# A change to a kernel

A Trainium2 kernel in raw Bass. Each change is traced through the code before it is run; then its result is given, and at the end why.

## The inputs

From the reference program:

~~~python
D_MODEL = 1024
BATCH = 1
SEQ = 1024
DEPTH = 1
MIX_WIDTH = D_MODEL
HEAD_DIM = 64
ATT_WIDTH = MIX_WIDTH // 2
ATT_HEADS = ATT_WIDTH // HEAD_DIM
IDX_HEADS = 4
IDX_DIM = HEAD_DIM
TOPK_MAX = 256
Q_BLOCK = 128
ROPE_THETA = 10000.0
INDEXER_SCALE = (IDX_HEADS ** -0.5) * (IDX_DIM ** -0.5)
SSD_WIDTH = MIX_WIDTH - ATT_WIDTH
SSD_HEAD_DIM = 64
SSD_HEADS = SSD_WIDTH // SSD_HEAD_DIM
SSD_GROUPS = 2
D_STATE = 64
CONV_WIDTH = 4
CONV_CH = SSD_WIDTH + 2 * SSD_GROUPS * D_STATE
CHUNK = 128
N_GROUPS_MOE = 4
EXPERTS_PER_GROUP = 4
N_EXPERTS = N_GROUPS_MOE * EXPERTS_PER_GROUP
TOP_K_IN_GROUP = 2
EXPERT_FF = 256
ALPHA = (2 * DEPTH) ** 0.25
BETA = (8 * DEPTH) ** -0.25
LN_EPS = 1e-5
IN_SPLIT_SIZES = (ATT_WIDTH, HEAD_DIM, HEAD_DIM, IDX_HEADS * IDX_DIM, IDX_DIM, IDX_HEADS, SSD_WIDTH, CONV_CH, SSD_HEADS)
IN_WIDTH = sum(IN_SPLIT_SIZES)
IN_SPLIT_POINTS = tuple(int(v) for v in np.cumsum(IN_SPLIT_SIZES)[:-1])
DEPTH_2 = 2
GRID_W = 64
NA_WIN_H = 8
NA_WIN_W = 16
def setup_inputs(seed=0):
    out = dict(first_inputs(seed))
    for name, value in second_inputs(seed + 1).items():
        if name != "x":
            out[name + "_2"] = value
    return out
def setup_inputs(seed=0):
    import zlib
    import numpy as np
    out = dict(_drawn_inputs(seed))
    spreads = {}
    factors = {'b_route_group': 5.802, 'b_route_expert': 5.144, 'swa_sink_2': 8.0, 'mla_q_norm_2': 2.681}
    for name, (base, spread) in spreads.items():
        noise = np.random.default_rng([zlib.crc32(name.encode()), seed]).standard_normal(out[name].shape)
        drawn = base * np.exp(spread * noise) if base else spread * noise
        out[name] = jnp.asarray(drawn.astype(out[name].dtype))
    for name, factor in factors.items():
        out[name] = (out[name] * factor).astype(out[name].dtype)
    return out
~~~

## The kernel

This version passes the check below. Parts that the changes do not touch are left out, as marked.

~~~python
from contextlib import ExitStack
import numpy as np
import concourse.bass as bass
from concourse import mybir
F32 = mybir.dt.float32
F32R = mybir.dt.float32r
U32 = mybir.dt.uint32
U16 = mybir.dt.uint16
I16 = mybir.dt.int16
BF16 = mybir.dt.bfloat16
ALU = mybir.AluOpType
ACT = mybir.ActivationFunctionType
AX = mybir.AxisListType
P = 128
S = 1024
D = 1024
T = S // P
KD = D // P
HALF = 512
BANK = 512
HEADS = 8
HD = 64
# ... lines 23 to 25 left out
SSD_HEADS = 8
# ... lines 27 to 39 left out
GRID_W = 64
GRID_H = S // GRID_W
NA_HEADS = 4
NA_H = 8
NA_W = 16
# ... lines 45 to 51 left out
QUERY_CHUNKS = (0, 1, 4, 5, 6)
# ... lines 53 to 60 left out
        self.before = None
# ... lines 62 to 73 left out
        self.book = book
        self.drain = drain
        self.names = names + (("moved",) if meanwhile else ())
        self.meanwhile = meanwhile
    def __enter__(self):
        book = self.book
# ... lines 80 to 84 left out
        block = self.opened.enter_context(nc.Block(no_gpsimd_drain=not self.drain))
        old = runs_of(book.before.sems) if book.before else []
        @block.sync
        def _(sp):
            for some in old:
                sp.sem_clear(some)
            for to, what in self.meanwhile:
                sp.dma_start(to, what).then_inc(self.sems[-1], 16)
        self.block = block
# ... lines 94 to 99 left out
            def _(sp):
                sp.wait_ge(self.sems[-1], 16 * len(self.meanwhile))
# ... lines 102 to 104 left out
        self.book.before = self
# ... lines 106 to 109 left out
    def step(self, ins):
        ins.then_inc(self.sem, 1)
        self.n += 1
        self.eng.wait_ge(self.sem, self.n)
def tile(t, size=P):
    return slice(t * size, (t + 1) * size)
def spread(ap, shape):
    return ap.unsqueeze(len(shape) - 1).broadcast_to(shape)
def turn(book, ps, ident, rows, turned, width, gain=None, meanwhile=()):
# ... lines 119 to 123 left out
        def _(pe):
            for g, (c, h) in enumerate(groups):
                if g >= 8:
                    if g % 2:
                        pe.wait_ge(by_dve, g // 2 - 3)
                    else:
                        pe.wait_ge(by_act, g // 2 - 3)
                for j in range(4):
                    t = 4 * h + j
                    last = nc.tensor.transpose(ps[:, g % 8, tile(j)], rows[:, t, tile(c)], ident[:, :])
                last.then_inc(full, 1)
        @block.scalar
        def _(act):
            for g, (c, h) in enumerate(groups):
                if g % 2 == 0:
                    act.wait_ge(full, g + 1)
                    out = turned[:, c, tile(h, HALF)]
                    if gain is None:
                        nc.scalar.activation(out, ps[:, g % 8, :], ACT.Copy).then_inc(by_act, 1)
                    else:
                        nc.scalar.activation(out, ps[:, g % 8, :], ACT.Copy, scale=gain[:, c:c + 1]).then_inc(by_act, 1)
        @block.vector
        def _(dve):
            for g, (c, h) in enumerate(groups):
                if g % 2 == 1:
                    dve.wait_ge(full, g + 1)
                    out = turned[:, c, tile(h, HALF)]
                    if gain is None:
                        nc.vector.tensor_copy(out, ps[:, g % 8, :]).then_inc(by_dve, 1)
                    else:
                        nc.vector.tensor_scalar(out, ps[:, g % 8, :], gain[:, c:c + 1], None,
                                                ALU.mult).then_inc(by_dve, 1)
def turn_split(book, ps, ident, rows, high, low, width, gain=None):
    nc = book.nc
    groups = [(c, h) for c in range(width // P) for h in range(2)]
    with Stage(book, "turned_full", "high_ready", "low_ready") as (block, full, high_ready, low_ready):
        @block.tensor
        def _(pe):
            for g, (c, h) in enumerate(groups):
                if g >= 8:
                    pe.wait_ge(low_ready, g - 7)
                for j in range(4):
                    last = nc.tensor.transpose(ps[:, g % 8, tile(j)], rows[:, 4 * h + j, tile(c)], ident[:, :])
                last.then_inc(full, 1)
        @block.scalar
        def _(act):
            for g, (c, h) in enumerate(groups):
                act.wait_ge(full, g + 1)
                out = high[:, c, tile(h, HALF)]
                if gain is None:
                    nc.scalar.activation(out, ps[:, g % 8, :], ACT.Copy).then_inc(high_ready, 1)
                else:
                    nc.scalar.activation(out, ps[:, g % 8, :], ACT.Copy, scale=gain[:, c:c + 1]).then_inc(high_ready, 1)
        @block.vector
        def _(dve):
            for g, (c, h) in enumerate(groups):
                dve.wait_ge(high_ready, g + 1)
                out = low[:, c, tile(h, HALF)]
                top = high[:, c, tile(h, HALF)].bitcast(F32)
                if gain is None:
                    nc.vector.tensor_tensor(out, ps[:, g % 8, :], top, ALU.subtract).then_inc(low_ready, 1)
                else:
                    nc.vector.scalar_tensor_tensor(out=out, in0=ps[:, g % 8, :], scalar=gain[:, c:c + 1], in1=top,
                                                   op0=ALU.mult, op1=ALU.subtract).then_inc(low_ready, 1)
def split_products(nc, out, pairs, halfway=None):
    terms = [t for lh, ll, rh, rl in pairs for t in ((lh, rh), (lh, rl), (ll, rh))]
# ... lines 190 to 192 left out
        last = nc.tensor.matmul(out, left, right, start=(n == 0), stop=(n == len(terms) - 1))
    return last
def keep_busy(nc, out, ident, turns):
    for _ in range(turns):
# ... lines 197 to 203 stand in the diff
    halves = [(pair["keys"] + BANK - 1) // BANK for pair in pairs]
    half_first = [sum(halves[:p]) for p in range(N)]
    chunks = [pair["keys"] // P for pair in pairs]
# ... lines 207 to 209 left out
    start = [widest - pair["keys"] for pair in pairs]
    sinks = [pair["sink"] for pair in pairs[:PLACES]]
# ... lines 212 to 218 left out
    with ExitStack() as ctx, Stage(
# ... lines 220 to 223 left out
        sb = lambda name, shape: ctx.enter_context(nc.sbuf_tensor(f"{name}{book.count}", shape, F32))
# ... lines 225 to 238 left out
            def _(sp):
                for to, what in transfers:
                    sp.dma_start(to, what).then_inc(loaded, 16)
# ... lines 242 to 298 left out
        def _(act):
            def exponential(p, i):
# ... lines 301 to 310 left out
                nc.scalar.activation(probs[:, p % 2, i, cols], logits[:, p % PLACES, i, cols], ACT.Exp, scale=scale,
                                     bias=less[:, p % 4, i:i + 1],
# ... lines 313 to 340 left out
        def _(dve):
# ... lines 342 to 375 left out
            def write(p):
# ... lines 377 to 382 left out
                nc.vector.tensor_tensor(pair["out"].rearrange("p (h d) -> p h d", d=HD),
                                        ps[:, 7, tile(p % 2)].rearrange("p (h d) -> p h d", d=HD),
                                        spread(over[:, p % 2, :], [P, 2, HD]), ALU.mult).then_inc(written, 1)
            if any(s is not None for s in sinks):
                for n, sink in enumerate(sinks):
                    nc.vector.tensor_scalar(logits[:, n, :, widest:widest + 1].rearrange("p i o -> p (i o)"), sink,
                                            1.0 / scale, None, ALU.mult)
# ... lines 390 to 393 left out
            maxima(1)
            for p in range(N):
# ... lines 396 to 401 stand in the diff
            write(N - 2)
            write(N - 1)
def attend_latent(book, ps, ident, q, k, v, mix, scale, meanwhile):
    nc = book.nc
    H, PAIRS = MLA_HEADS, MLA_HEADS // 2
    N = T * H
    with ExitStack() as ctx, Stage(
# ... lines 409 to 412 left out
        sb = lambda name, shape: ctx.enter_context(nc.sbuf_tensor(f"{name}{book.count}", shape, F32))
# ... lines 414 to 536 left out
                                   "turned_full", "first_cos", "cos_done", "sin_done", "rotated") as (block, *sems):
# ... lines 538 to 540 left out
        sb = lambda name, shape: ctx.enter_context(nc.sbuf_tensor(name, shape, F32))
# ... lines 542 to 546 left out
        def _(sp):
            for k in range(KD):
                sp.dma_start(wt[:, k, :, :], A["w_turned_index"][:, k]).then_inc(slab_in[k], 16)
                sp.dma_start(xt[:, k, :], A["xt"][tile(k), :]).then_inc(slab_in[k], 16)
            sp.dma_start(wr[:, :, :], A["w_rows_small"]).then_inc(w_rows_in, 16)
            for to, what in ((turner[:, :], A["turner64"]), (cos, halves(A["cos64"])), (sin, halves(A["sin64"]))):
                sp.dma_start(to, what).then_inc(tables_in, 16)
# ... lines 554 to 582 left out
        def _(pool):
            pool.wait_ge(tables_in, 48)
            for m in range(1, M):
                pool.wait_ge(kept, 2 * m + 2)
                nc.gpsimd.tensor_tensor(halves(by_cos[:, m, :]), halves(raw[:, INDEX_CHUNKS[m], :]), cos,
                                        ALU.mult).then_inc(cos_done, 1)
        @block.scalar
        def _(act):
            for m in range(M):
                for h in range(2):
                    act.wait_ge(full, 2 * m + h + 1)
                    nc.scalar.activation(raw[:, INDEX_CHUNKS[m], tile(h, HALF)], ps[:, 2 * m + h, :],
                                         ACT.Copy).then_inc(kept, 1)
            for t in range(T):
                act.wait_ge(small_full, t + 1)
                nc.scalar.activation(small[:, t, :], ps[:, 6 + t % 2, 0:SMALL], ACT.Copy).then_inc(small_read, 1)
# ... lines 599 to 617 left out
def choose_keys(book, ps, A, xt, raw, small, xbc, z, masks, moff, spare, turner, cos, sin, meanwhile):
# ... lines 619 to 637 left out
    with ExitStack() as ctx, Stage(book, "causal_in", "w_in0", "w_in1", "w_in2", "w_z_in", "edge_zero", "projected",
# ... lines 639 to 645 left out
        sb = lambda name, shape: ctx.enter_context(nc.sbuf_tensor(name, shape, F32))
# ... lines 647 to 684 left out
        def _(pool):
            nc.gpsimd.memset(xbc[:, :, 0:CONV - 1], 0.0).then_inc(edge_zero, 1)
            for n in range(ROTATED):
                pool.wait_ge(kept, kept_of[n])
                if n >= 1:
                    pool.wait_ge(rotated, n)
                nc.gpsimd.tensor_tensor(halves(by_cos), halves(raw[:, OTHER_CHUNKS[n], :]), cos,
                                        ALU.mult).then_inc(cos_done, 1)
# ... lines 693 to 741 left out
        def _(act):
# ... lines 743 to 748 left out
            def count(keys, edges, into):
                for n in range(NA):
                    width = score[ND + n].shape[1]
                    ins = nc.scalar.activation(over[:, n * S:n * S + width], keys[n], ACT.Sign,
                                               bias=edges[:, n:n + 1], accum_out=into[:, n:n + 1])
                chain.step(ins)
            def search(keys, edges, wanted, bits):
                for b in range(bits - 1, -1, -1):
                    count(keys, edges, signs)
                    for n in range(NA):
                        ins = nc.scalar.activation(taken[:, n:n + 1], signs[:, n:n + 1], ACT.Sign,
                                                   bias=wanted[:, n:n + 1])
                    chain.step(ins)
                    for n in range(NA):
                        ins = nc.scalar.activation(edges[:, n:n + 1], taken[:, n:n + 1], ACT.Identity,
                                                   bias=edges[:, n:n + 1], scale=-(2.0 ** (b - 1)))
# ... lines 765 to 786 left out
            for n in range(NA):
                ins = nc.scalar.activation(wanted_low[:, n:n + 1], signs[:, n:n + 1], ACT.Identity,
                                           bias=wanted_low[:, n:n + 1])
# ... lines 790 to 802 left out
        def _(dve):
# ... lines 804 to 902 left out
            for n, sc in enumerate(score):
# ... lines 904 to 922 left out
                                                          op0=ALU.is_le, op1=ALU.mult))
                chain.step(nc.vector.tensor_tensor(above, above, equal, ALU.add))
# ... lines 925 to 937 stand in the diff
        u3 = sb("u3", [P, T, H])
        adt = sb("adt", [P, T, H])
        cum = sb("cum", [P, T, H])
        less_cum = sb("less_cum", [P, T, H])
        grown = sb("grown", [P, T, H])
# ... lines 943 to 952 stand in the diff
                for g in range(T * 2):
                    t, part = divmod(g, 2)
                    if g >= 6:
                        pe.wait_ge(read, g - 5)
# ... lines 957 to 960 left out
                pe.wait_ge(adt_ready, 1)
                nc.tensor.matmul(ps[:, 6, 0:T * H], upto[:, :], adt[:, :, :].rearrange("p t h -> p (t h)"),
# ... lines 963 to 968 stand in the diff
                act.wait_ge(exp_x, 1)
                nc.scalar.activation(u1[:, :, :], u1[:, :, :], ACT.Exp, scale=-1.0).then_inc(exp_a, 1)
                act.wait_ge(one_more, 1)
                nc.scalar.activation(u3[:, :, :], u2[:, :, :], ACT.Ln).then_inc(logged, 1)
                for g in range(T * 2):
                    t, part = divmod(g, 2)
                    act.wait_ge(full, g + 1)
# ... lines 976 to 981 stand in the diff
                nc.scalar.activation(last_fade[:, :, :], u2[:, :, :], ACT.Exp).then_inc(fades, 1)
            @block.vector
            def _(dve):
                chain = Chain(dve, steps)
                over = bias[:, :].unsqueeze(1).broadcast_to([P, T, H])
                chain.step(nc.vector.tensor_tensor(dt[:, :, :], raw_dt, over, ALU.add))
                chain.step(nc.vector.tensor_scalar(u1[:, :, :], dt[:, :, :], -1.0, None, ALU.mult))
                nc.vector.tensor_tensor(u1[:, :, :], u1[:, :, :], dt[:, :, :], ALU.max).then_inc(exp_x, 1)
                dve.wait_ge(exp_a, 2)
                nc.vector.tensor_scalar(u2[:, :, :], u1[:, :, :], 1.0, None, ALU.add).then_inc(one_more, 1)
                dve.wait_ge(one_more, 1)
                dve.wait_ge(logged, 1)
# ... lines 994 to 1002 left out
                rate = a_log[:, :].unsqueeze(1).broadcast_to([P, T, H])
                chain.step(nc.vector.tensor_tensor(adt[:, :, :], dt[:, :, :], rate, ALU.mult))
                nc.vector.tensor_scalar(adt[:, :, :], adt[:, :, :], -1.0, None, ALU.mult).then_inc(adt_ready, 1)
                dve.wait_ge(cum_full, 2)
                cums = ps[:, 6, 0:T * H].rearrange("p (t h) -> p t h", t=T)
                lasts = ps[:, 7, 0:T * H].rearrange("p (t h) -> p t h", t=T)
                chain.step(nc.vector.tensor_copy(cum[:, :, :], cums))
# ... lines 1010 to 1023 stand in the diff
            xdec = sb("xdec", [P, 2, H * HD])
            state = sb("state", [P, G * HD])
            state_new = sb("state_new", [P, G * HD])
            fade_pair = sb("fade_pair", [P, T, G])
            skipped = sb("skipped", [P, 2, H * HD])
            yo = sb("yo", [P, H * HD])
            junk = sb("junk2_ssd", [P, 2, HALF])
# ... lines 1031 to 1044 stand in the diff
                    if c >= 1:
                        pe.wait_ge(pairs_ready, 2 * c)
                    for g in range(2):
                        half = slice(g * STATE, (g + 1) * STATE)
# ... lines 1049 to 1056 stand in the diff
                        inside(c + 1)
                    pe.wait_ge(x_ready, c + 1)
                    if c >= 1:
# ... lines 1060 to 1072 left out
                    pe.wait_ge(pairs_ready, 2 * c + 2)
                    for h in range(H):
                        last = nc.tensor.matmul(ps[:, 4, h * HD:(h + 1) * HD], pairs[:, c % 2, h, :],
                                                xdt[:, c % 2, h * HD:(h + 1) * HD], start=True, stop=True,
                                                skip_group_check=True)
                    last.then_inc(inner_full, 1)
# ... lines 1079 to 1082 left out
            def _(act):
                def square(c):
                    act.wait_ge(gated, c + 1)
# ... lines 1086 to 1089 left out
                for c in range(T):
                    act.wait_ge(spans_full, c + 1)
                    if c >= 1:
                        act.wait_ge(pairs_ready, 2 * c)
                    for h in range(H):
                        ins = nc.scalar.activation(spans[:, h, :], ps[:, h // 4, tile(h % 4)], ACT.Exp,
                                                   bias=less_cum[:, c, h:h + 1])
                    ins.then_inc(spans_ready, 1)
# ... lines 1098 to 1101 left out
                act.wait_ge(means, 1)
                nc.scalar.activation(root[:, :], ss[:, :], ACT.Sqrt).then_inc(roots, 1)
            @block.gpsimd
# ... lines 1105 to 1110 stand in the diff
                        .then_inc(decayed, 1)
                pool.wait_ge(decayed, 2)
                for c in range(T):
                    if c >= 2:
                        pool.wait_ge(inner_full, c - 1)
                        pool.wait_ge(y_ready, c - 1)
                    nc.gpsimd.tensor_tensor(heads(xdt[:, c % 2, :]), heads(xs[:, c, 0:HALF]),
                                            spread(dt[:, c, :], [P, H, HD]), ALU.mult).then_inc(pool_steps, 1)
                    pool.wait_ge(pool_steps, c + 1)
                    nc.gpsimd.tensor_tensor(heads(xdec[:, c % 2, :]), heads(xdt[:, c % 2, :]),
                                            spread(fade[:, c, :], [P, H, HD]), ALU.mult).then_inc(x_ready, 1)
                    nc.gpsimd.tensor_tensor(heads(skipped[:, c % 2, :]), heads(xs[:, c, 0:HALF]),
                                            spread(skip[:, :], [P, H, HD]), ALU.mult).then_inc(skip_ready, 1)
            @block.vector
            def _(dve):
# ... lines 1126 to 1136 stand in the diff
                    if c >= 2:
                        dve.wait_ge(inner_full, c - 1)
                    for g in range(2):
# ... lines 1140 to 1151 stand in the diff
                    if c == 0:
                        dve.wait_ge(decayed, 2)
                        nc.vector.tensor_copy(state[:, :], ps[:, 6, 0:256]).then_inc(state_ready, 1)
                    else:
                        dve.wait_ge(outer_full, c)
                        chain.step(nc.vector.tensor_tensor(heads(state_new[:, :]), heads(state[:, :]),
                                                           spread(fade_pair[:, c, :], [P, G, HD]), ALU.mult))
# ... lines 1159 to 1161 left out
                    dve.wait_ge(inner_full, c + 1)
# ... lines 1163 to 1174 left out
                    dve.wait_ge(y_ready, c + 1)
                    nc.vector.tensor_tensor(y, y, z[:, c, :], ALU.mult).then_inc(gated, 1)
                dve.wait_ge(gated, T)
# ... lines 1178 to 1187 stand in the diff
    with ExitStack() as ctx, Stage(book, "w_in2", "w_in3", "rows_in0", "rows_in1", "rows_in2",
                                   "rows_in3", "rows_in4", "rows_in5", "rows_in6", "rows_in7",
                                   "group_squares", "group_means", "group_roots", "grouped", "split_full",
                                   "split_high", "split_low", "route_in", "high_ready",
                                   "low_ready", "gained", "full", "read", "squares", "means", "roots", "dve_steps",
                                   "normed", "turned_full", "turned_read", "routed", "kept0", "kept1", "kept2", "kept3",
# ... lines 1194 to 1202 left out
        w_high = ctx.enter_context(nc.sbuf_tensor(f"w_high{book.count}", [P, KD, D], F32R))
        w_low = ctx.enter_context(nc.sbuf_tensor(f"w_low{book.count}", [P, KD, D], F32R))
# ... lines 1205 to 1207 left out
        ss, root = stats[:, 0, 0:T], stats[:, 1, 0:T]
# ... lines 1209 to 1414 left out
def mix_out_norm(book, ps, A, ident, high, low, rows, gain, shift, stats, logit):
    nc = book.nc
    W = logit.shape[2]
    units = [(h, slice(4 * q, 4 * q + 4)) for h in range(2) for q in range(2)]
    with ExitStack() as ctx, Stage(book, "w_in0", "w_in1", "w_in2", "w_in3", "rows_in0", "rows_in1", "rows_in2",
# ... lines 1420 to 1429 left out
        w_high = ctx.enter_context(nc.sbuf_tensor(f"w_high{book.count}", [P, KD, D], F32R))
        w_low = ctx.enter_context(nc.sbuf_tensor(f"w_low{book.count}", [P, KD, D], F32R))
        turned = ctx.enter_context(nc.sbuf_tensor("turned_tiles", [P, 2, KD, P], F32))
        w_route = ctx.enter_context(nc.sbuf_tensor("w_route", [P, KD, W], F32))
        bias = ctx.enter_context(nc.sbuf_tensor("b_route", [P, W], F32))
        bn = ctx.enter_context(nc.sbuf_tensor(f"bn{book.count}", [P, T, 2, 6], F32))
        mv = ctx.enter_context(nc.sbuf_tensor(f"mv{book.count}", [P, T, 2], F32))
        var, root = stats[:, 0, 0:T], stats[:, 1, 0:T]
# ... lines 1438 to 1605 left out
def route_one(book, A, logit, picked, weights, raw, meanwhile):
    nc = book.nc
    GR, PER = 4, 4
    with ExitStack() as ctx, Stage(book, "shifted", "exps", "dve_steps", "falling_ready", meanwhile=meanwhile) as (
            block, shifted, exps, steps, falling_ready):
        sb = lambda name, shape: ctx.enter_context(nc.sbuf_tensor(name, shape, F32))
# ... lines 1612 to 1620 left out
        both = sb("both", [P, T, PER])
        inner = sb("inner", [P, T, PER])
# ... lines 1623 to 1625 left out
        def _(sp):
            for e in range(RAW_SLOTS):
                sp.dma_start(raw[:, e, :], A["expert_units_1"][e]).then_inc(A["raw_in"][e], 16)
        @block.scalar
        def _(act):
            act.wait_ge(shifted, 1)
            nc.scalar.activation(b[:, :, :], b[:, :, :], ACT.Exp).then_inc(exps, 1)
            act.wait_ge(shifted, 2)
            nc.scalar.activation(second_w, second_w, ACT.Exp).then_inc(exps, 1)
        @block.gpsimd
        def _(pool):
            for j in range(4):
                nc.gpsimd.memset(falling[:, :, j], float(4 - j)).then_inc(falling_ready, 1)
# ... lines 1639 to 1678 left out
def place_tokens(book, ps, A, picked, ones, consts, slots, block_tokens, block_expert, block_slot, expert_ends):
    nc = book.nc
    E = EXPERTS
# ... lines 1682 to 1686 left out
        sb = lambda name, shape: ctx.enter_context(nc.sbuf_tensor(name, shape, F32))
        both = sb("both_picked", [P, E, T])
        inside = sb("inside_row", [P, E, T])
# ... lines 1690 to 1725 left out
        def _(pool):
            nc.gpsimd.memset(inside[:, :, 1:T], 1.0).then_inc(rows_ready, 1)
            nc.gpsimd.memset(inside[:, :, 0:1], 0.0).then_inc(rows_ready, 1)
# ... lines 1729 to 1791 left out
        sb = lambda name, shape, dt=F32: ctx.enter_context(nc.sbuf_tensor(name, shape, dt))
# ... lines 1793 to 1859 left out
                def step(b, half):
                    if there(b + 3):
                        gather(b + 3, 1 - half)
# ... lines 1863 to 1912 left out
                def step(b, half):
                    if there(b + 1):
                        up(b + 1, 1 - half, (0, 1))
                    turn_hid(b)
                    if there(b + 1):
                        up(b + 1, 1 - half, (2, 3))
                    if there(b + 2):
                        turn_rows(b + 2, half)
                    down(b, half)
# ... lines 1922 to 2057 left out
        var, root = stats[:, 0, 0:T], stats[:, 1, 0:T]
# ... lines 2059 to 2064 left out
        def _(sp):
            sp.dma_start(gain[:, :], gain_from).then_inc(gain_in, 16)
            sp.dma_start(shift[:, :], shift_from).then_inc(shift_in, 16)
            for t in range(T):
                if t in BY_DVE:
                    sp.wait_ge(shifted_dve, BY_DVE.index(t) + 1)
                else:
                    sp.wait_ge(shifted, by_pool.index(t) + 1)
                sp.dma_start(after[:, t, :], rows[:, t, :]).then_inc(stored, 16)
            sp.wait_ge(stored, 16 * T)
# ... lines 2075 to 2150 left out
def project_two(book, ps, A, layer, ident, high, low, qk, places, rows_out, scratch, band, sink, stats, summed, meanwhile):
# ... lines 2152 to 2168 left out
    raw = scratch[:, 4:8, :].rearrange("p (j a) b -> p j (a b)", j=2)
    PLACES = 6
    junk = scratch[:, 2:4, :]
    ss, root = stats[:, 0, 0:T], stats[:, 1, 0:T]
    mine = bass.ds(layer * P, P)
    with ExitStack() as ctx, Stage(book, "rows_in0", "rows_in1", "rows_in2", "rows_in3", "rows_in4", "rows_in5",
# ... lines 2175 to 2287 left out
        def _(act):
# ... lines 2289 to 2311 left out
            def keep(g):
# ... lines 2313 to 2315 left out
                if kind == "rows":
                    W = WIDTHS[m]
# ... lines 2318 to 2416 left out
    H = MLA_HEADS
# ... lines 2418 to 2432 left out
    root = stats[:, 1, 0:2 * T].rearrange("p (t n) -> p t n", n=2)
# ... lines 2434 to 2439 left out
        sb = lambda name, shape: ctx.enter_context(nc.sbuf_tensor(f"{name}{book.count}", shape, F32))
# ... lines 2441 to 2454 left out
        def _(sp):
            sp.dma_start(gain[:, :], A["latent_gain"][mine]).then_inc(gain_in, 16)
            sp.dma_start(wq[:, :, :], A["mla_w_uq"][mine]).then_inc(w_in, 16)
            sp.dma_start(wkv[:, :], A["mla_w_ukv"][mine]).then_inc(w_in, 16)
            sp.dma_start(turner[:, :], A["turner96"]).then_inc(tables_in, 16)
            sp.dma_start(cos[:, :], A["cos96"]).then_inc(tables_in, 16)
            sp.dma_start(sin[:, :], A["sin96"]).then_inc(tables_in, 16)
# ... lines 2462 to 2571 left out
        def _(pool):
            pool.wait_ge(tables_in, 48)
            for n, what in enumerate(turning):
                pool.wait_ge(read, place[what] + 1)
                if n >= 2:
                    pool.wait_ge(rotated, n - 1)
                nc.gpsimd.tensor_tensor(by_cos[0:MLA_D, n % 2, :], turned(n), cos[0:MLA_D, tile(what[1], HALF)],
                                        ALU.mult).then_inc(cos_done, 1)
# ... lines 2580 to 2637 left out
        sb = lambda name, shape, dt=F32: ctx.enter_context(nc.sbuf_tensor(f"{name}{book.count}", shape, dt))
# ... lines 2639 to 2649 left out
        def _(sp):
            for what, to in units:
                sp.dma_start(to, what).then_inc(units_in, 16)
            sp.wait_ge(units_in, 16 * len(units))
        @block.tensor
        def _(pe):
            pe.wait_ge(aff_ready, 1)
            for j in range(T // 2):
                last = nc.tensor.transpose(ps[0:BOTH, 0, tile(j)], by_half[:, j, :, :].rearrange("p h e -> p (h e)"),
                                           ident[:, :])
            last.then_inc(aff_turned, 1)
            pe.wait_ge(chosen, 1)
            for n in range(4):
                last = nc.tensor.transpose(ps[:, 2, n * BOTH:(n + 1) * BOTH], lists[:, n, :], ident[0:BOTH, 0:BOTH])
            last.then_inc(slots_full, 1)
        @block.scalar
        def _(act):
            act.wait_ge(shifted, 1)
            nc.scalar.activation(aff[:, :, :], aff[:, :, :], ACT.Exp).then_inc(exps, 1)
# ... lines 2669 to 2702 left out
UNITS, UP_UNITS, RAW_UNITS = 12, 8, 6
# ... lines 2704 to 2707 left out
def experts_two(book, ps, A, layer, taken_in, summed, kept, ident, gain, gates, index, raw, rows_dram, sum_dram):
    nc = book.nc
    UP, RING, AHEAD = UP_UNITS, 6, 4
    with ExitStack() as ctx:
        sb = lambda name, shape, dt=F32: ctx.enter_context(nc.sbuf_tensor(f"{name}{book.count}", shape, dt))
# ... lines 2713 to 2726 left out
        with Stage(book, *unit_sems, "high_ready", "low_ready", "unit_used", "x_turned", "x_high_ready",
# ... lines 2728 to 2733 left out
            def _(sp):
                def load_unit(e, n):
                    sp.wait_ge(low_ready, e * UNITS + n - RAW_UNITS + 1)
                    sp.dma_start(raw[n % RAW_UNITS], expert_unit(A, layer, e, n)).then_inc(unit_in[n % RAW_UNITS], 16)
                for n in range(RAW_UNITS, UNITS):
                    load_unit(0, n)
                with sp.Fori(1, EXPERTS) as e:
                    for n in range(UNITS):
                        load_unit(e, n)
# ... lines 2743 to 2826 left out
            def _(act):
# ... lines 2828 to 2833 left out
                def high_x(e):
                    for h in range(2):
                        act.wait_ge(x_turned, 2 * e + h + 1)
                        for j in range(4):
                            c = 4 * h + j
                            ins = nc.scalar.activation(x_high[:, c, :], ps[:, h, tile(j)], ACT.Copy,
                                                       scale=gain[:, c:c + 1])
# ... lines 2841 to 2871 left out
            def _(dve):
# ... lines 2873 to 2886 left out
                def hidden(e, h):
# ... lines 2888 to 2891 left out
                def low_hid(e, h):
                    dve.wait_ge(h_high_ready, 2 * e + h + 1)
                    four = slice(4 * h, 4 * h + 4)
# ... lines 2895 to 2934 left out
def neighbourhood_pairs(qk, v, bias, bias_mid, out):
    pairs = []
# ... lines 2937 to 2949 left out
def sparse_pairs(raw, small, masks, moff, out):
    pairs = []
    for t in range(T):
        keys = (t + 1) * P
        mask = masks[:, moff[t]:moff[t] + keys]
        values = [small[:, c, V0:V0 + HD] for c in range(t + 1)]
        for j in range(HEADS // 2):
            pairs.append(dict(q=raw[:, j, tile(t)], k=(raw[0:HD, 6, 0:keys], raw[HD:P, 6, 0:keys]), keys=keys,
                              add=(mask, mask), values=(values, values), out=out[:, t, tile(j)], sink=None))
    return pairs
def window_pairs(qk, v, band, sink, out):
    pairs = []
# ... lines 2962 to 2972 left out
def block_one(book, ps, A, ident, ones, stats):
    nc = book.nc
    moff = [P * t * (t + 1) // 2 for t in range(T)]
    sb = lambda ctx, name, shape: ctx.enter_context(nc.sbuf_tensor(name, shape, F32))
    with ExitStack() as mid:
        heads_out = sb(mid, "heads_out", [P, T, D])
        ssd = heads_out[:, :, HALF:D]
        with ExitStack() as choice:
# ... lines 2981 to 2986 stand in the diff
                turner = sb(early, "turner", [P, P])
                cos, sin = ssd[:, 0:2, :], ssd[:, 2:4, :]
                upto = sb(early, "upto", [P, P])
# ... lines 2990 to 2996 stand in the diff
                    choose_keys(book, ps, A, xt, raw, small, xbc, z, masks, moff, ssd[:, 4:8, :], turner, cos, sin,
# ... lines 2998 to 3007 stand in the diff
            gain = sb(part, "ln1_gain", [P, D])
            shift = sb(part, "ln1_shift", [P, D])
            high = part.enter_context(nc.sbuf_tensor("mix_high", [P, KD, S], F32R))
            low = part.enter_context(nc.sbuf_tensor("mix_low", [P, KD, S], F32R))
            mix_out_norm(book, ps, A, ident, high, low, rows, (gain, A["ln1_g"].broadcast_to([P, D])),
                         (shift, A["ln1_b"].broadcast_to([P, D])), stats, logit[:, :, :])
        weights = sb(mid, "pick_weights", [P, 2, T])
        slots = mid.enter_context(nc.sbuf_tensor("slots", [P, 2, T], U32))
        with ExitStack() as part:
# ... lines 3017 to 3021 left out
            with ExitStack() as choice:
                picked = sb(choice, "picked", [P, 2, T, EXPERTS])
                consts = [sb(choice, "onwards", [P, P]), sb(choice, "count", [P, P]), sb(choice, "eights", [P, 8]),
# ... lines 3025 to 3038 left out
        def _(sp):
            for to, what in pairs:
                sp.dma_start(to, what).then_inc(loaded, 16)
            sp.wait_ge(loaded, 16 * len(pairs))
def block_two(book, ps, A, ident, stats):
    nc = book.nc
    sb = lambda ctx, name, shape, dt=F32: ctx.enter_context(nc.sbuf_tensor(f"{name}{book.count}", shape, dt))
# ... lines 3046 to 3053 left out
def layer_two(book, ps, A, layer, taken_in, summed, kept, ident, stats, sb):
    nc = book.nc
    with ExitStack() as whole:
# ... lines 3057 to 3066 left out
        with ExitStack() as attention:
# ... lines 3068 to 3073 left out
            with ExitStack() as near:
# ... lines 3075 to 3081 left out
                bias = sb(near, "na_bias", [P, NA_HEADS, (2 * NA_H - 2) * GRID_W])
# ... lines 3083 to 3107 left out
        with ExitStack() as part:
            more = sb(part, "more_raw", [P, RAW_UNITS - 4, 2048])
            as_units = mix[:, :, :].rearrange("p (n a) d -> p n (a d)", a=2)
            raw = [as_units[:, n, :] for n in range(4)] + [more[:, n, :] for n in range(RAW_UNITS - 4)]
# ... lines 3112 to 3115 left out
def finish_two(book, A, summed, stats, sb):
    nc = book.nc
    ss, root = stats[:, 0, 0:T], stats[:, 1, 0:T]
    with ExitStack() as ctx:
        rows = sb(ctx, "final_rows", [P, T, D])
# ... lines 3121 to 3124 left out
        with Stage(book, *row_sems, "gain_in", "squares", "means", "roots", "inverses", "scaled", "stored") as (
# ... lines 3126 to 3129 left out
            def _(sp):
                sp.dma_start(gain[:, :], A["final_norm"].broadcast_to([P, D])).then_inc(gain_in, 16)
                sp.wait_ge(summed, 16 * EXPERTS * LAYERS)
                for t in range(T):
                    sp.dma_start(rows[:, t, :], A["residual_rows"][:, t, :]).then_inc(row_in[t], 16)
                for t in range(T):
                    sp.wait_ge(scaled, t + 1)
                    sp.dma_start(A["out"][tile(t), :], out[:, t, :]).then_inc(stored, 16)
                sp.wait_ge(stored, 16 * T)
# ... lines 3139 to 3153 left out
            def _(dve):
                def scale(t):
# ... lines 3156 to 3170 left out
def program(nc, A):
    with ExitStack() as ctx:
        ps = ctx.enter_context(nc.psum_tensor("ps", [P, 8, BANK], F32))
        ident = ctx.enter_context(nc.sbuf_tensor("ident", [P, P], F32))
        ones = ctx.enter_context(nc.sbuf_tensor("ones", [P, P], F32))
        stats = ctx.enter_context(nc.sbuf_tensor("stats", [P, 2, 3 * T], F32))
        book = Book(nc)
# ... lines 3178 to 3186 left out
        load(book, [(ident[:, :], A["ident"]), (ones[:, :], A["ones"])])
        block_one(book, ps, A, ident, ones, stats)
        block_two(book, ps, A, ident, stats)
def constants():
    f = np.float32
    out = {"ident": np.eye(P, dtype=f), "ones": np.ones((P, P), f)}
# ... lines 3193 to 3199 stand in the diff
    out["causal"] = np.ascontiguousarray(hidden.T)
    def rope(dim, before, after):
        inv = (f(10000.0) ** (-np.arange(0, dim, 2, dtype=f) / f(dim))).astype(f)
        ang = np.arange(S, dtype=f)[:, None] * inv[None, :]
        c, s = np.cos(ang).astype(f).T, np.sin(ang).astype(f).T
        cos = np.concatenate([np.ones((before, S), f), c, c, np.ones((after, S), f)])
        sin = np.concatenate([np.zeros((before, S), f), s, s, np.zeros((after, S), f)])
# ... lines 3207 to 3217 left out
    inside = (c[None, :] >= first[:, None]) & (c[None, :] < first[:, None] + NA_W)
# ... lines 3219 to 3241 left out
    rows = lambda w: w.reshape(experts, KD, P, D).transpose(0, 2, 1, 3)
# ... lines 3243 to 3255 left out
    A = constants()
# ... lines 3257 to 3270 left out
        A[n] = i[n]
# ... lines 3272 to 3283 left out
    rows = np.concatenate([r(512, 768), r(768, 1024), r(1024, 1152), r(1696, 1824), r(1152, 1184)])
# ... lines 3285 to 3315 left out
    A = {n: nc.dram_tensor("in_" + n, a.shape, mybir.dt.from_np(a.dtype), kind="ExternalInput").ap()
         for n, a in arrays.items()}
# ... lines 3318 to 3321 left out
~~~

## The check

Each version is built for the chip and then run in the instruction-level simulator with its race detector on. The run must end, and the outputs must be finite and agree with the reference within bounds. A version can fail by a data race, a semaphore race, a deadlock, NaN or inf, wrong values, a read of memory that it has not written, or a refusal by the build. The simulator fills memory that was never written with NaN and refuses most reads of bytes that still belong to an earlier tile.

## Change 1, to the kernel above

~~~diff
--- before.py
+++ after.py
@@ -197,7 +197,7 @@
         nc.tensor.transpose(out, ident[:, :], ident[:, :])
 def halves(ap):
     return ap.rearrange("p (a b) -> p a b", a=2)
-def attend_pairs(book, ps, ident, pairs, scale, widest, tables=None):
+def attend_pairs(book, ps, ident, pairs, scale, widest, tables=None, gated=None):
     nc = book.nc
     N = len(pairs)
     PLACES, SUMS = 3, 5
@@ -396,6 +396,11 @@
                 if p + 2 < N:
                     maxima(p + 2)
                 copy_groups(p)
+                if gated and 4 <= p < 4 + T:
+                    rows, root, weight = gated
+                    nc.vector.scalar_tensor_tensor(out=rows[:, p - 4, :], in0=rows[:, p - 4, :],
+                                                   scalar=root[:, p - 4:p - 3], in1=weight, op0=ALU.mult,
+                                                   op1=ALU.mult)
                 if p >= 3:
                     write(p - 3)
             write(N - 3)
@@ -925,13 +930,13 @@
                 chain.step(nc.vector.tensor_scalar(sc, above, 0.0, HIDE, ALU.is_equal, ALU.mult))
 def state_space(book, ps, A, ident, ones, mixed, small, z, ssd, consts):
     nc = book.nc
-    upto, bias, a_log, skip, norm_w = consts
+    upto, bias, a_log, skip, hidden, places, root = consts
     H = SSD_HEADS
+    TH = T * H
     G = H // 2
     with ExitStack() as ctx:
         sb = lambda name, shape: ctx.enter_context(nc.sbuf_tensor(name, shape, F32))
         xs = sb("xs", [P, T, 5 * P])
-        hidden = sb("hidden", [P, 4, P])
         dt = sb("dt", [P, T, H])
         u1 = sb("u1", [P, T, H])
         u2 = sb("u2", [P, T, H])
@@ -943,10 +948,16 @@
         fade = sb("fade", [P, T, H])
         last_fade = sb("last_fade", [P, T, H])
         ss = sb("ss_ssd", [P, T])
-        root = sb("root_ssd", [P, T])
-        with Stage(book, "full", "read", "exp_a", "exp_x", "one_more", "logged", "adt_ready", "cum_full", "cum_read",
-                   "fades", "dve_steps", meanwhile=[(hidden[:, :, :], A["hidden"])]) as (
-                block, full, read, exp_a, exp_x, one_more, logged, adt_ready, cum_full, cum_read, fades, steps):
+        rounded = lambda name, shape: ctx.enter_context(nc.sbuf_tensor(name, shape, F32R))
+        ident_r = rounded("ident_r", [P, P])
+        hidden_r = rounded("hidden_r", [P, 4, P])
+        chunk_r = rounded("chunk_r", [TH, T, P])
+        cum_high = rounded("cum_high", [TH, P])
+        cum_low = sb("cum_low", [TH, P])
+        with Stage(book, "full", "read", "exp_a", "exp_x", "one_more", "logged", "adt_ready", "cum_full", "turned_full",
+                   "high_read", "cum_read", "fades", "dve_steps") as (
+                block, full, read, exp_a, exp_x, one_more, logged, adt_ready, cum_full, turned_full, high_read,
+                cum_read, fades, steps):
             raw_dt = small[:, :, DT0:DT0 + H]
             @block.tensor
             def _(pe):
@@ -963,6 +974,13 @@
                                  start=True, stop=True).then_inc(cum_full, 1)
                 nc.tensor.matmul(ps[:, 7, 0:T * H], ones[:, :], adt[:, :, :].rearrange("p t h -> p (t h)"),
                                  start=True, stop=True).then_inc(cum_full, 1)
+                nc.tensor.matmul(ps[0:TH, 7, 2 * P:3 * P], adt[:, :, :].rearrange("p t h -> p (t h)"), upto[:, :],
+                                 start=True, stop=True, skip_group_check=True).then_inc(turned_full, 1)
+            @block.gpsimd
+            def _(pool):
+                nc.gpsimd.tensor_copy(ident_r[:, :], ident[:, :])
+                nc.gpsimd.tensor_copy(hidden_r[:, :, :], hidden[:, :].unsqueeze(1).broadcast_to([P, 4, P]))
+                nc.gpsimd.tensor_copy(chunk_r[:, :, :], spread(places[0:TH, H:H + T], [TH, T, P]))
             @block.scalar
             def _(act):
                 nc.scalar.activation(a_log[:, :], a_log[:, :], ACT.Exp).then_inc(exp_a, 1)
@@ -976,6 +994,8 @@
                     w = HALF if part == 0 else P
                     nc.scalar.activation(xs[:, t, part * HALF:part * HALF + w], ps[:, g % 6, 0:w],
                                          ACT.Copy).then_inc(read, 1)
+                act.wait_ge(turned_full, 1)
+                nc.scalar.activation(cum_high[:, :], ps[0:TH, 7, 2 * P:3 * P], ACT.Copy).then_inc(high_read, 1)
                 act.wait_ge(cum_read, 1)
                 nc.scalar.activation(grown[:, :, :], cum[:, :, :], ACT.Exp).then_inc(fades, 1)
                 nc.scalar.activation(fade[:, :, :], u1[:, :, :], ACT.Exp).then_inc(fades, 1)
@@ -1010,14 +1030,19 @@
                 chain.step(nc.vector.tensor_scalar(less_cum[:, :, :], cum[:, :, :], -1.0, None, ALU.mult))
                 chain.step(nc.vector.tensor_copy(u2[:, :, :], lasts))
                 nc.vector.tensor_tensor(u1[:, :, :], u2[:, :, :], cum[:, :, :], ALU.subtract).then_inc(cum_read, 1)
-        with Stage(book, "a_upto_ready", "spans_full", "spans_ready", "pairs_full", "pairs_ready", "x_ready",
+                dve.wait_ge(turned_full, 1)
+                dve.wait_ge(high_read, 1)
+                nc.vector.tensor_tensor(cum_low[:, :], ps[0:TH, 7, 2 * P:3 * P], cum_high[:, :].bitcast(F32),
+                                        ALU.subtract)
+        with Stage(book, "sums_ready", "spans_full", "spans_ready", "pairs_full", "pairs_ready", "x_ready",
                    "inner_full", "outer_full", "state_full", "state_ready", "decayed", "skip_ready", "y_ready",
                    "gated", "squares", "means", "roots", "pool_steps", "dve_steps") as (
-                block, a_upto_ready, spans_full, spans_ready, pairs_full, pairs_ready, x_ready, inner_full,
+                block, sums_ready, spans_full, spans_ready, pairs_full, pairs_ready, x_ready, inner_full,
                 outer_full, state_full, state_ready, decayed, skip_ready, y_ready, gated, squares, means, roots,
                 pool_steps, steps), ExitStack() as inner:
             sb = lambda name, shape: inner.enter_context(nc.sbuf_tensor(name, shape, F32))
-            a_upto = sb("a_upto", [P, H, P])
+            sums_high = inner.enter_context(nc.sbuf_tensor("sums_high", [TH, H, P], F32R))
+            sums_low = inner.enter_context(nc.sbuf_tensor("sums_low", [TH, H, P], F32R))
             spans = sb("spans", [P, H, P])
             pairs = sb("pairs", [P, 2, H, P])
             xdt = sb("xdt", [P, 2, H * HD])
@@ -1031,14 +1056,18 @@
             @block.tensor
             def _(pe):
                 def span(c):
-                    pe.wait_ge(a_upto_ready, c + 1)
+                    if c == 0:
+                        pe.wait_ge(sums_ready, 2)
+                    if c >= 1:
+                        pe.wait_ge(spans_ready, c)
                     for h in range(2):
-                        if c >= 1 and h == 0:
-                            pe.wait_ge(spans_ready, c)
-                        nc.tensor.matmul(ps[:, h, :], ident[:, :], hidden[:, :, :].rearrange("p a b -> p (a b)"),
+                        four = slice(4 * h, 4 * h + 4)
+                        nc.tensor.matmul(ps[:, h, :], ident_r[:, :], hidden_r[:, :, :].rearrange("p a b -> p (a b)"),
                                          start=True, stop=False)
-                        last = nc.tensor.matmul(ps[:, h, :], ones[:, :],
-                                                a_upto[:, 4 * h:4 * h + 4, :].rearrange("p a b -> p (a b)"),
+                        nc.tensor.matmul(ps[:, h, :], chunk_r[:, c, :],
+                                         sums_high[:, four, :].rearrange("p a b -> p (a b)"), start=False, stop=False)
+                        last = nc.tensor.matmul(ps[:, h, :], chunk_r[:, c, :],
+                                                sums_low[:, four, :].rearrange("p a b -> p (a b)"),
                                                 start=False, stop=True)
                     last.then_inc(spans_full, 1)
                 def inside(c):
@@ -1049,8 +1078,8 @@
                         last = nc.tensor.matmul(ps[:, 2 + g, 0:P], mixed[half, 4, tile(c)], mixed[half, 5, tile(c)],
                                                 start=True, stop=True)
                     last.then_inc(pairs_full, 1)
+                inside(0)
                 span(0)
-                inside(0)
                 span(1)
                 for c in range(T):
                     if c + 1 < T:
@@ -1105,6 +1134,8 @@
             def _(pool):
                 def heads(ap):
                     return ap.rearrange("p (h d) -> p h d", d=HD)
+                nc.gpsimd.tensor_tensor(sums_low[:, :, :], cum_low[:, :].unsqueeze(1).broadcast_to([TH, H, P]),
+                                        spread(places[0:TH, 0:H], [TH, H, P]), ALU.mult).then_inc(sums_ready, 1)
                 for g in range(2):
                     half = slice(g * STATE, (g + 1) * STATE)
                     nc.gpsimd.tensor_copy(fade_pair[half, :, :], last_fade[half, :, g * G:(g + 1) * G])\
@@ -1126,11 +1157,6 @@
                 def heads(ap):
                     return ap.rearrange("p (h d) -> p h d", d=HD)
                 chain = Chain(dve, steps)
-                def steps_upto(c):
-                    if c >= 1:
-                        dve.wait_ge(spans_full, c)
-                    nc.vector.tensor_tensor(a_upto[:, :, :], upto[:, :].unsqueeze(1).broadcast_to([P, H, P]),
-                                            spread(adt[:, c, :], [P, H, P]), ALU.mult).then_inc(a_upto_ready, 1)
                 def pairs_of(c):
                     dve.wait_ge(spans_ready, c + 1)
                     dve.wait_ge(pairs_full, c + 1)
@@ -1140,12 +1166,11 @@
                         nc.vector.tensor_tensor(pairs[:, c % 2, 4 * g:4 * g + 4, :], spans[:, 4 * g:4 * g + 4, :],
                                                 ps[:, 2 + g, 0:P].unsqueeze(1).broadcast_to([P, 4, P]),
                                                 ALU.mult).then_inc(pairs_ready, 1)
-                steps_upto(0)
-                steps_upto(1)
+                nc.vector.tensor_tensor(sums_high[:, :, :],
+                                        cum_high[:, :].bitcast(F32).unsqueeze(1).broadcast_to([TH, H, P]),
+                                        spread(places[0:TH, 0:H], [TH, H, P]), ALU.mult).then_inc(sums_ready, 1)
                 pairs_of(0)
                 for c in range(T):
-                    if c + 2 < T:
-                        steps_upto(c + 2)
                     if c + 1 < T:
                         pairs_of(c + 1)
                     dve.wait_ge(state_full, c + 1)
@@ -1178,10 +1203,7 @@
                 dve.wait_ge(squares, T)
                 nc.vector.tensor_scalar(ss[:, :], ss[:, :], 1.0 / HALF, LN_EPS, ALU.mult, ALU.add).then_inc(means, 1)
                 dve.wait_ge(roots, 1)
-                chain.step(nc.vector.reciprocal(root[:, :], root[:, :]))
-                for c in range(T):
-                    nc.vector.scalar_tensor_tensor(out=ssd[:, c, :], in0=ssd[:, c, :], scalar=root[:, c:c + 1],
-                                                   in1=norm_w[:, :], op0=ALU.mult, op1=ALU.mult)
+                nc.vector.reciprocal(root[:, :], root[:, :])
 def mix_out_square(book, ps, A, mine, ident, high, low, w, gain_row, gain, rows, stats, junk, logit):
     nc = book.nc
     units = [(h, slice(4 * q, 4 * q + 4)) for h in range(2) for q in range(2)]
@@ -2981,6 +3003,8 @@
             raw = sb(choice, "raw", [P, ROPE_CHUNKS, S])
             small = sb(choice, "small", [P, T, SMALL])
             masks = sb(choice, "masks", [P, moff[T - 1] + S])
+            norm_w = sb(choice, "norm_w", [P, BANK])
+            root = sb(choice, "root_ssd", [P, T])
             with ExitStack() as early:
                 xbc = sb(early, "xbc", [P, XBC_CHUNKS, S + CONV - 1])
                 z = heads_out[:, :, 0:HALF]
@@ -2990,7 +3014,8 @@
                 dt_bias = sb(early, "dt_bias", [P, SSD_HEADS])
                 a_log = sb(early, "a_log", [P, SSD_HEADS])
                 skip = sb(early, "skip", [P, SSD_HEADS])
-                norm_w = sb(early, "norm_w", [P, BANK])
+                hidden = sb(early, "hidden", [P, P])
+                places = sb(early, "places", [P, SSD_HEADS + T])
                 with ExitStack() as projection:
                     xt = sb(projection, "xt", [P, KD, S])
                     project_index(book, ps, A, ident, xt, raw, small, turner, cos, sin)
@@ -2998,10 +3023,12 @@
                                 [(upto[:, :], A["upto"]), (dt_bias[:, :], A["dt_bias"].broadcast_to([P, SSD_HEADS])),
                                  (a_log[:, :], A["a_log"].broadcast_to([P, SSD_HEADS])),
                                  (skip[:, :], A["d_skip"].broadcast_to([P, SSD_HEADS])),
+                                 (hidden[:, :], A["hidden"]), (places[:, :], A["places"]),
                                  (norm_w[:, :], A["ssd_norm_w"].broadcast_to([P, BANK]))])
                 state_space(book, ps, A, ident, ones, xbc[:, :, 0:S], small, z, ssd,
-                            (upto, dt_bias, a_log, skip, norm_w))
-            attend_pairs(book, ps, ident, sparse_pairs(raw, small, masks, moff, heads_out), HD ** -0.5, S)
+                            (upto, dt_bias, a_log, skip, hidden, places, root))
+            attend_pairs(book, ps, ident, sparse_pairs(raw, small, masks, moff, heads_out), HD ** -0.5, S,
+                         gated=(ssd, root, norm_w[:, :]))
         rows = heads_out
         logit = sb(mid, "logit", [P, T, 4 + EXPERTS])
         with ExitStack() as part:
@@ -3193,7 +3220,10 @@
     out["upto"] = np.triu(np.ones((P, P), f))
     out["onwards"] = np.tril(np.ones((P, P), f))
     hidden = np.where(np.arange(P)[:, None] <= np.arange(P)[None, :], f(0), f(HIDE)).astype(f)
-    out["hidden"] = np.ascontiguousarray(np.broadcast_to(hidden[:, None, :], (P, 4, P)))
+    out["hidden"] = hidden
+    row = np.arange(P)[:, None]
+    out["places"] = np.concatenate([row % SSD_HEADS == np.arange(SSD_HEADS), row // SSD_HEADS == np.arange(T)],
+                                   axis=1).astype(f)
     out["count"] = np.ascontiguousarray(np.broadcast_to(np.arange(P, dtype=f), (P, P)))
     out["eights"] = np.ascontiguousarray(np.broadcast_to(np.arange(8, dtype=f) * P, (P, 8)))
     out["token"] = np.arange(S, dtype=f).reshape(T, P).T
~~~

### Trace

1. Hunks in order.
 - `attend_pairs` gains `gated`, a DVE in-place scaling of `rows[:, p - 4, :]` for p 4 to 11.
 - `state_space` takes `hidden, places, root` as arguments. It adds `ident_r`, `hidden_r`, `chunk_r`, `cum_high` and `cum_low`, the semaphores `turned_full` and `high_read`, a third matmul into bank 7, a Pool block, an ACT copy and a DVE subtract.
 - The second stage swaps `a_upto` and `a_upto_ready` for `sums_high`, `sums_low` and `sums_ready`. `span` becomes three F32R matmuls into banks 0 and 1, and `inside(0)` moves first.
 - The final norm loop leaves the stage. `norm_w` and `root` move to `choice`, `hidden` and `places` to `early`, and the constants are reshaped.

2. Stage names: the first stage lists 13 names and unpacks 13, with `meanwhile` and its "moved" semaphore gone. The second only renames its first entry. The counts agree.

3. Is the new algebra the old value? The third matmul gives out[th, k] = sum over j of adt[j, th]·upto[j, k], the running sum, with th = 8t + h. `places` columns 0 to 7 hold `row % 8 == h`, and columns 8 to 15 hold `row // 8 == t`. For c = 3, `chunk_r[:, 3, :]` is one on rows 24 to 31, and `sums_high[:, h, :]` is nonzero on rows with th % 8 = h. The product keeps only th = 24 + h. The old `ones` by `upto * adt` product gave the same number. High and low parts both enter, so rounding to F32R leaves only the residue of the low part. Values hold.

4. Shapes: `chunk_r[:, c, :]` is [64, 128], and `sums_high[:, four, :]` flattens to [64, 512], one bank. The `start=True` identity product comes first in each bank, followed by two accumulating products. This is one group per bank, legal.

5. Does PE read the Pool copies before they land? `ident_r`, `hidden_r` and `chunk_r` carry no increment, and `no_gpsimd_drain=not self.drain` leaves the block end in doubt. However, Pool's first instruction of the next stage writes `sums_low` and increments `sums_ready`, and PE runs `pe.wait_ge(sums_ready, 2)` before `span(0)`, their first reader. The Trainium skill's GPSIMD page says each core takes instruction N+1 only after its share of N, and that an instruction completes when all eight cores are done. The second increment therefore covers the earlier copies. Two producers meet a wait for their full total, so no mixed count passes either.

6. Who makes `cum_low` visible to Pool? DVE writes it last in the first stage, and Pool reads it in the next. The stage end separates them; the printed lines withhold a drain option only from GpSimd. `cum_high` is written by ACT, and DVE has waited `high_read`.

7. Do the removed waits matter? The old `a_upto` reuse needed `spans_full`. The new sums are written once, so no reuse exists. Banks 0 and 1 reuse is held by `pe.wait_ge(spans_ready, c)`: at c = 1 it waits 1, and at c = 7 it waits 7. ACT raises `spans_ready` after reading both banks. For c = 0, `inside(0)` has no wait in its printed line, and `span(0)` needs only Pool and DVE first instructions, neither of which waits for PE. No cycle appears.

8. Moved norm: `root` gets its reciprocal from DVE at the end of the second stage and is read by DVE in the next stage at p = 4. `norm_w` is loaded in the `choose_keys` list and now lives in `choice`. `ssd` is columns 512 to 1023 of `heads_out`, while `sparse_pairs` outputs `tile(j)`, j 0 to 3, columns 0 to 511. N is 32, so p 4 to 11 covers all eight rows. Disjoint and complete.

9. Space: `state_space` additions are 512 + 2048 + 4096 + 1024 + 8192 + 576 bytes, less 2048 + 4096, about 10 KiB per partition. The full total cannot be formed from the printed lines.

10. Bank 7 in the first stage: PE issues `ps[:, 7, 0:T * H]` with `cum_full`, then immediately `ps[0:TH, 7, 2 * P:3 * P]` with `turned_full`. DVE passes `dve.wait_ge(cum_full, 2)`, copies `cums`, computes `less_cum`, then runs `tensor_copy(u2, lasts)`, which reads bank 7 on all partitions. What orders that read against the third matmul? `dve.wait_ge(turned_full, 1)` comes only after the `cum_read` instruction. PE waits for nothing between its second and third matmuls. The columns, 0 to 63 and 256 to 383, are disjoint, but partitions 0 to 63 of bank 7 are shared.

11. A second pair: ACT passes `act.wait_ge(turned_full, 1)` and reads bank 7 columns 256 to 383 for `cum_high`. The DVE `lasts` read has no wait on either side of it tied to that. `high_read` orders only the later subtract. The Trainium skill's PSUM page counts any two different engines on one bank × quadrant as a collision, read against read and disjoint columns included.

12. Could time hide it? DVE has two chained steps before `lasts`, so the matmul may be over; ACT may be starting just then. No semaphore decides. `attend_pairs` also places two tiles in bank 7 (`tile(p % 2)`), but its PE waits are left out, so it does not settle whether disjoint columns are tolerated.

13. Weighing: algebra, counts, lifetimes and Pool visibility close. The unclosed point is bank 7, with PE write or ACT read against the DVE `lasts` read unordered. It is a hazard possible by schedule, and it touches no common bytes, so a byte-level check would let it through. The forecast is a bank conflict, at moderate confidence.

Verdict before the run: it fails with a data race (chance of passing: 49 in 100).

### Result

The version failed with a data race.

~~~text
PsumBankConflict: PSUM bank conflict (core 0): DVE READ(ps) and the earlier Activation READ(ps) both use PSUM bank 7, partitions 0-31, and nothing orders them: the earlier instruction is Activation instruction #288 and engine DVE is only synchronized with Activation instructions through #281.
Prior Instruction I-1878 : ACT Activation wait:S[turned_full_4]>=1 out=[dt.float32r@cum_high_set:[[128, 64], [1, 128]]] in=[dt.float32@ps_set+3840:[[4096, 64], [1, 128]], 0, 1, 0] func=ActivationFunctionType.Copy  update:S[high_read_4]++1
Current Instruction I-1920 : DVE TensorCopy wait:S[dve_steps_4]>=14 out=[dt.float32@u2_set:[[64, 128], [1, 64]]] in=[dt.float32@ps_set+3584:[[4096, 128], [1, 64]]]  update:S[dve_steps_4]++1
~~~

## Trying a fix

Step 11 found this: Activation #288 (I-1878) is the `cum_high` copy, and DVE I-1920, the `lasts` copy, is ordered only through Activation #281. DVE must wait `high_read` before that copy; waiting `turned_full` there too closes step 10's PE write, keeping the product in bank 7.

~~~diff
--- before.py
+++ after.py
@@ -1029,8 +1029,8 @@
                 chain.step(nc.vector.tensor_copy(cum[:, :, :], cums))
                 chain.step(nc.vector.tensor_scalar(less_cum[:, :, :], cum[:, :, :], -1.0, None, ALU.mult))
+                dve.wait_ge(turned_full, 1)
+                dve.wait_ge(high_read, 1)
                 chain.step(nc.vector.tensor_copy(u2[:, :, :], lasts))
                 nc.vector.tensor_tensor(u1[:, :, :], u2[:, :, :], cum[:, :, :], ALU.subtract).then_inc(cum_read, 1)
-                dve.wait_ge(turned_full, 1)
-                dve.wait_ge(high_read, 1)
                 nc.vector.tensor_tensor(cum_low[:, :], ps[0:TH, 7, 2 * P:3 * P], cum_high[:, :].bitcast(F32),
                                         ALU.subtract)
~~~

Every DVE read of bank 7 now follows the third matmul and ACT's copy. No cycle arises: ACT raises `high_read` before it waits `cum_read`, and PE's third product needs only earlier DVE work. Counts and space are unchanged. The remaining risk is a later fault that the stopped run hid, such as the unsignalled Pool copies or the moved norm; the trace's reasoning on both looks sound. Chance of passing: 85 in 100.

The patched version passed the check.

The run confirms that the two moved waits order the `lasts` copy; without a chip run, it shows only the simulator's verdict. The patch cures the fault and keeps the change. It gives up the overlap of `lasts` and the `cum_read` subtract with the third product and with the last of ACT's 16 `xs` copies: PE's last wait on `read` is for 10, so at most six of them can still be open after `cum_full`. "PE's third product needs only earlier DVE work" is false: PE also passes `pe.wait_ge(read, g - 5)`, raised by ACT, without a cycle.

## Why change 1 failed

The rule comes from the PSUM page of the Trainium skill: two engines may not use one bank and quadrant at once, read against read and disjoint columns included. Before the change, in the printed lines, only the `ones` matmul and the `lasts` read touched bank 7 in this stage, ordered by `cum_full`. A chip would be harmed when the accesses overlap: the page reports PSUM_COLLISION and wrong data.

The trace in hindsight. The forecast was right. Step 11 decided it; step 10's pair, the third matmul against the same read, was also unordered, but the message does not name it. The patched version orders both. The result settles step 12's doubt: the check refuses unordered accesses by two engines to disjoint columns of one bank and quadrant. Steps 6 and 8 rested on left-out lines for the stage end; step 5 read Pool completion from the skill page. The patched version keeps the Pool copies, the `cum_low` hand-over and the moved norm, so the simulator accepts those; on a chip they are not run.

To carry over. When a change puts a further matmul result into a PSUM bank that another engine still reads, check that every access by a second engine to that bank and quadrant is ordered by a wait, whatever the columns and even for two reads.
